# A change to a kernel

A Trainium2 kernel in Tile for eight cores. Each change is traced through the code before it is run; then its result is given, and at the end why.

## The inputs

From the reference program:

~~~python
D_MODEL = 1024
BATCH = 1
SEQ = 512
DEPTH = 1
EPS = 1e-5
GLA_HEADS = 4
GLA_DK = 128
GLA_DV = 256
GLA_RANK = 16
GLA_TAU = 16.0
GLA_CHUNK = 64
GLA_QK_DIM = GLA_HEADS * GLA_DK
GLA_V_DIM = GLA_HEADS * GLA_DV
SSD_DINNER = 2 * D_MODEL
SSD_HEADDIM = 64
SSD_HEADS = SSD_DINNER // SSD_HEADDIM
SSD_GROUPS = 4
SSD_HPG = SSD_HEADS // SSD_GROUPS
SSD_STATE = 128
SSD_CONV = 4
SSD_CONV_PAD = (1, 2)
SSD_CHUNK = 64
SSD_BC_DIM = SSD_GROUPS * SSD_STATE
SSD_CONV_DIM = SSD_DINNER + 2 * SSD_BC_DIM
N_EXPERTS = 32
TOP_K = 4
D_FF = D_MODEL
SWIGLU_LIMIT = 7.0
SWIGLU_ALPHA = 1.702
MOE_BLOCK = 128
IN_WIDTHS = (GLA_QK_DIM, GLA_QK_DIM, GLA_V_DIM, GLA_V_DIM, GLA_RANK, GLA_RANK,
             SSD_DINNER, SSD_CONV_DIM, 2 * SSD_HEADS, D_MODEL, D_MODEL)
D_IN_PROJ = sum(IN_WIDTHS)
kernel_name = 'hybrid_gla_ssd_moe_block'
_drawn_inputs = setup_float32
def setup_float32(seed: int = 0) -> dict:
    key = jax.random.key(0)
    ks = iter(jax.random.split(key, 32))
    nrm = lambda shape, scale: jax.random.normal(next(ks), shape, jnp.float32) * scale
    gain = lambda shape: 1.0 + nrm(shape, 0.02)
    L = DEPTH
    u = jax.random.uniform(next(ks), (2, L, SSD_HEADS), jnp.float32)
    dt0 = jnp.exp(u * (math.log(0.1) - math.log(0.001)) + math.log(0.001))
    dt_bias = dt0 + jnp.log(-jnp.expm1(-dt0))
    a_log = jnp.log(jax.random.uniform(next(ks), (2, L, SSD_HEADS), jnp.float32, 1.0, 16.0))
    return {
        'x': nrm((BATCH, SEQ, D_MODEL), 1.0),
        'norm_mix_g': gain((L, D_MODEL)),
        'w_in': nrm((L, D_MODEL, D_IN_PROJ), D_MODEL ** -0.5),
        'gla_fw2_f': nrm((L, GLA_RANK, GLA_QK_DIM), GLA_RANK ** -0.5),
        'gla_fb_f': nrm((L, GLA_QK_DIM), 0.1),
        'gla_fw2_b': nrm((L, GLA_RANK, GLA_QK_DIM), GLA_RANK ** -0.5),
        'gla_fb_b': nrm((L, GLA_QK_DIM), 0.1),
        'gla_norm_g': gain((L, GLA_DV)),
        'conv_w': nrm((L, SSD_CONV, SSD_CONV_DIM), SSD_CONV ** -0.5),
        'conv_b': nrm((L, SSD_CONV_DIM), 0.02),
        'dt_bias_f': dt_bias[0],
        'dt_bias_b': dt_bias[1],
        'a_log_f': a_log[0],
        'a_log_b': a_log[1],
        'ssd_d': 1.0 + nrm((L, SSD_HEADS), 0.1),
        'ssd_norm_g': gain((L, SSD_DINNER)),
        'w_up_gla': nrm((L, GLA_V_DIM, D_MODEL), GLA_V_DIM ** -0.5),
        'w_up_ssd': nrm((L, SSD_DINNER, D_MODEL), SSD_DINNER ** -0.5),
        'w_out': nrm((L, D_MODEL, D_MODEL), D_MODEL ** -0.5),
        'norm_ffn_g': gain((L, D_MODEL)),
        'w_router': nrm((L, D_MODEL, N_EXPERTS), D_MODEL ** -0.5),
        'b_router': nrm((L, N_EXPERTS), 0.01),
        'w1': nrm((L, N_EXPERTS, D_MODEL, 2 * D_FF), D_MODEL ** -0.5),
        'b1': nrm((L, N_EXPERTS, 2 * D_FF), 0.01),
        'w2': nrm((L, N_EXPERTS, D_FF, D_MODEL), D_FF ** -0.5),
        'b2': nrm((L, N_EXPERTS, D_MODEL), 0.01),
        'norm_final_g': gain((D_MODEL,)),
    }
def setup_float32(seed=0):
    import zlib
    import numpy as np
    out = dict(_drawn_inputs(seed))
    spreads = {}
    factors = {'gla_norm_g': 2.956, 'b1': 8.0, 'b2': 8.0, 'norm_final_g': 2.845}
    for name, (base, spread) in spreads.items():
        noise = np.random.default_rng([zlib.crc32(name.encode()), seed]).standard_normal(out[name].shape)
        drawn = base * np.exp(spread * noise) if base else spread * noise
        out[name] = jnp.asarray(drawn.astype(out[name].dtype))
    for name, factor in factors.items():
        out[name] = (out[name] * factor).astype(out[name].dtype)
    return out
def setup_inputs():
    return {k: jnp.asarray(v).astype(jnp.bfloat16) for k, v in setup_float32(0).items()}
~~~

## The kernel

This version passes the check below. Parts that the changes do not touch are left out, as marked.

~~~python
import numpy as np
import ml_dtypes
import concourse.bass as bass
from concourse import mybir
ACT = mybir.ActivationFunctionType
ALU = mybir.AluOpType
BF = mybir.dt.bfloat16
F32 = mybir.dt.float32
HF = mybir.dt.float16
EPS = 1e-5
EXT = 12288
GROUPS = [list(range(8))]
C8 = ("core_a", "core_b", "hbm")
C4 = ("core_a", "core_b")
def input_shard_spec():
    return {
        "gla_fw2_f": (None, None, C4),
        "gla_fw2_b": (None, None, C4),
        "gla_fb_f": (None, C4),
        "gla_fb_b": (None, C4),
        "dt_bias_f": (None, C8),
        "dt_bias_b": (None, C8),
# ... lines 23 to 61 left out
def kernel(tc, ins, outs):
# ... lines 63 to 65 left out
    pid = nc.partition_id()
    hd = pid // 2
    pidv = nc.vector.partition_id()
# ... lines 69 to 74 left out
    with st:
        cp = st.enter_context(tc.sbuf_pool(name="cp", bufs=1))
        mixst = contextlib.ExitStack()
        ov = st.enter_context(tc.sbuf_pool(name="ov", bufs=1))
        ps = st.enter_context(tc.psum_pool(name="ps", bufs=8))
        def pst(shape=(128, 512), dt=F32):
            return ps.tile(list(shape), dt, tag="ps", name="ps")
        class Reg:
            def __init__(self, base, size):
                self.cur, self.end = base, base + size
            def tile(self, shape, dt, name, **kw):
                n = int(np.prod(shape[1:])) * (4 if dt == F32 else 2)
                o = self.cur
                self.cur = o + (n + 31) // 32 * 32
                assert self.cur <= self.end, (name, self.cur, self.end)
                return ov.tile(shape, dt, name=name, offset=o)
            def ring(self, shape, dt, name, bufs):
                return [self.tile(shape, dt, name + str(i)) for i in range(bufs)]
        SL = 16384
        def slot(i, n=1):
            return Reg(i * SL, n * SL)
# ... lines 96 to 103 left out
        wt = {}
        def load_chunk(i, sl, gate=None):
            e, nm, src = chunks[i]
            t = slot(sl).tile([128, 8, 1024], BF, name="wc%d" % i)
            if gate is not None:
                g.tensor_copy(out=t[0:1, 0:8:4, 0:1], in_=gate)
            for hh in range(2):
                nc.sync.dma_start(out=t[:, hh * 4 : hh * 4 + 4, :], in_=src[:, hh * 4 : hh * 4 + 4, :])
            wt[e, nm] = t
        cb = cp.tile([128, 2048], BF, name="cb")
        cf = cp.tile([128, 168], F32, name="cf")
        identh = cp.tile([128, 128], HF, name="identh")
        nhalf = cp.tile([128, 4], F32, name="nhalf")
        g.memset(nhalf[:], -0.5)
        epsc = cp.tile([128, 1], F32, name="epsc")
        g.memset(epsc[:], EPS)
        rA = slot(2)
        x_sb = rA.tile([128, 4, 1024], BF, name="x_sb")
        xn = rA.tile([128, 4, 1024], HF, name="xn")
# ... lines 123 to 130 left out
        w_ld = rW.tile([128, 8, 40], BF, name="w_ld")
# ... lines 132 to 134 left out
        colb = cp.tile([128, 80], BF, name="colb")
        cols = cp.tile([128, 80], F32, name="cols")
        g.memset(colb[:], 0.0)
        cpos = [0]
        def col(src, n=1, parts=slice(0, 128), at=None):
            o = cpos[0] if at is None else at
            if at is None:
                cpos[0] += n
            g.dma_start(out=colb[parts, o : o + n], in_=src)
            return cols[:, o : o + n]
        p1 = lambda a: a.rearrange("(p o) -> p o", o=1)
        gmix = col(ins["norm_mix_g"][0].rearrange("(k p) -> p k", p=128), 8)
        v.tensor_copy(out=cols[:, 0:8], in_=colb[:, 0:8])
        def rsq(dst, src, n, eps, parts=128):
            v.tensor_scalar(out=dst, in0=src, scalar1=n, scalar2=eps, op0=ALU.mult, op1=ALU.add)
            w = dst.shape[-1]
            g.tensor_tensor(out=dst, in0=dst, in1=nhalf[0:parts, 0:w], op=ALU.pow)
        ss = ap.tile([128, 4], F32, name="ss")
        rstd = ap.tile([128, 4], F32, name="rstd")
        xnT = rX.tile([128, 8, 512], HF, name="xnT")
        junk = rW.tile([128, 1024], BF, name="junk")
        junk2 = rW.tile([128, 1024], BF, name="junk2")
# ... lines 157 to 173 left out
        o_ = cpos[0]
# ... lines 175 to 182 left out
        fw2 = cp.tile([32, 2, 128], BF, name="fw2")
# ... lines 184 to 188 left out
        ident = cb[:, 0:128]
        negf, negb = cb[:, 128:256], cb[:, 256:384]
        maskf, maskb = cb[:, 384:512], cb[:, 512:640]
        upper, ones = cb[:, 640:768], cb[:, 768:896]
        iota1 = cb[:, 896:1024]
        sel = cb[:, 1024:2048].rearrange("p (r m) -> p r m", r=8)
        identf = cf[:, 0:128]
        def load_w(name, off, n):
            t = rW.tile([128, 8, n], BF, name=name)
            nc.sync.dma_start(out=t[:], in_=win[0, :, bass.ds(off, n)].rearrange("(kt p) c -> p kt c", p=128))
            return t
        w_q = load_w("w_q", hd * 128, 128)
        w_k = load_w("w_k", hd * 128 + 512, 128)
        w_x = load_w("w_x", pid * 256 + 5152, 256)
        w_B = load_w("w_B", hd * 128 + 7200, 128)
        w_C = load_w("w_C", hd * 128 + 7712, 128)
        w_v = load_w("w_v", pid * 128 + 1024, 128)
        w_z = load_w("w_z", pid * 256 + 3104, 256)
        w_r = load_w("w_r", pid * 128 + 2048, 128)
        w_gg = load_w("w_gg", pid * 128 + 8288, 128)
        w_gs = load_w("w_gs", pid * 128 + 9312, 128)
        v.tensor_copy(out=cols[:, 8:12], in_=colb[:, 8:12])
        cwx = col(ins["conv_w"][0, :, bass.ds(pid * 256, 128)].rearrange("k p -> p k"), 4)
        cwx2 = col(ins["conv_w"][0, :, bass.ds(pid * 256 + 128, 128)].rearrange("k p -> p k"), 4)
        cwB = col(ins["conv_w"][0, :, bass.ds(hd * 128 + 2048, 128)].rearrange("k p -> p k"), 4)
        cwC = col(ins["conv_w"][0, :, bass.ds(hd * 128 + 2560, 128)].rearrange("k p -> p k"), 4)
        cbB = col(p1(ins["conv_b"][0, bass.ds(hd * 128 + 2048, 128)]))
        cbC = col(p1(ins["conv_b"][0, bass.ds(hd * 128 + 2560, 128)]))
        dbc = col(ins["ssd_d"][0:1, :].partition_broadcast(128), 4)
        cbx = cp.tile([1, 256], BF, name="cbx")
# ... lines 219 to 221 left out
        load_chunk(0, 0, gate=cols[0:1, c2 - 2 : c2].unsqueeze(2))
        load_chunk(1, 1)
        gng = col(ins["gla_norm_g"][0].rearrange("(c p) -> p c", p=128), 2)
        sng = col(ins["ssd_norm_g"][0].rearrange("(c p) -> p c", p=128), 16)
        gfn = col(ins["norm_ffn_g"][0].rearrange("(k p) -> p k", p=128), 8)
        c3 = cpos[0]
        wr_b = cp.tile([128, 8, 32], BF, name="wr_b")
        g.dma_start(out=wr_b[:], in_=ins["w_router"][0].rearrange("(k p) c -> p k c", p=128))
        gffn_bc = cp.tile([64, 1024], BF, name="gffn_bc")
        g.dma_start(out=gffn_bc[:], in_=ins["norm_ffn_g"][0:1, :].partition_broadcast(64))
        br_bc = cp.tile([64, 32], BF, name="br_bc")
        g.dma_start(out=br_bc[:], in_=ins["b_router"][0:1, :].partition_broadcast(64))
        x_own = cp.tile([64, 1024], BF, name="x_own")
        for q in range(4):
            g.dma_start(out=x_own[q * 16 : (q + 1) * 16, :], in_=ins["x"][0, bass.ds(pid * 16 + q * 128, 16), :])
        b2_sb = cp.tile([32, 1024], BF, name="b2_sb")
# ... lines 238 to 241 left out
        load_chunk(2, 2)
        def projT(w, c0=0, n=128):
            p_ = pst()
            for k in range(8):
                pe.matmul(p_[0:n, :], lhsT=w[:, k, c0 : c0 + n], rhs=xnT[:, k, :], start=(k == 0), stop=(k == 7))
            return p_
        p_ld = projT(w_ld, 0, 40)
        lrT = ap.tile([32, 512], HF, name="lrT")
        v.tensor_copy(out=lrT[:], in_=p_ld[0:32, :])
        R8 = slice(32, 40)
        ea = ap.tile([128, 1], F32, name="ea")
        s.activation(out=ea[R8, :], in_=dts[R8, 1:2], func=ACT.Exp)
        rw = rS.tile([128, 7, 512], F32, name="rw")
        LA, A_, B_, T1, T2, T3, DT = range(7)
        PC, T4 = T1, T2
        tinyc = ap.tile([128, 1], F32, name="tinyc")
        g.memset(tinyc[:], 1e-18)
        onec = ap.tile([128, 1], F32, name="onec")
        v.memset(onec[:], 1.0)
        def R(k):
            return rw[R8, k, :]
# ... lines 263 to 273 left out
        PA = ap.tile([128, 512], BF, name="PA")
        PB = ap.tile([128, 512], BF, name="PB")
# ... lines 276 to 286 left out
        rf = ap.tile([128, 12], F32, name="rf")
# ... lines 288 to 293 left out
        bd = ap.tile([128, 8, 4], F32, name="bd")
        v.tensor_tensor(out=bd[R8], in0=cf[R8, 128:160].rearrange("p (r i) -> p r i", r=8), in1=rf[R8, 8:12].unsqueeze(1).to_broadcast([8, 8, 4]), op=ALU.mult)
        th_r = ap.ring([128, 512], F32, "th", 2)
        thc = [0]
        def silu2(dst, p_):
            th = th_r[thc[0] % 2]
            thc[0] += 1
            w = p_.shape[-1]
            s.activation(out=th[:, 0:w], in_=p_, func=ACT.Tanh, scale=0.5)
            v.scalar_tensor_tensor(out=dst, in0=th[:, 0:w], scalar=1.0, in1=p_, op0=ALU.add, op1=ALU.mult)
        q_ps = projT(w_q)
        qT = ap.tile([128, 512], HF, name="qT")
        s.activation(out=qT[:], in_=q_ps[:], func=ACT.Copy, scale=128.0 ** -0.5)
        k_ps = projT(w_k)
        kT = ap.tile([128, 512], HF, name="kT")
        v.tensor_copy(out=kT[:], in_=k_ps[:])
        gw = rX.tile([128, 4, 512], F32, name="gw")
        bc_ = ap.tile([128, 2, 2, 8], F32, name="bc_")
        cum = []
        for d, fb in ((0, fbf), (1, fbb)):
# ... lines 314 to 326 left out
            for sg, c in ((0, 1.0 / 16), (1, -1.0 / 16)):
                v.tensor_scalar(out=bc_[:, d, sg, 0:4], in0=Lt[:, 64::128], scalar1=c, scalar2=None, op0=ALU.mult)
                o0 = 127 if d == 0 else 128
                v.tensor_scalar(out=bc_[:, d, sg, 4:7], in0=Lt[:, o0 : o0 + 257 : 128], scalar1=c, scalar2=None, op0=ALU.mult)
        rC = Reg(ap.cur, 8192)
        xp = ap.tile([128, 4, 516], HF, name="xp")
        g.memset(xp[:, :, 0:1], 0.0)
        g.memset(xp[:, :, 513:516], 0.0)
        for n, (w, c0) in enumerate(((w_x, 0), (w_x, 128), (w_B, 0), (w_C, 0))):
            p_ = projT(w, c0)
            if n % 2 == 0:
                s.copy(out=xp[:, n, 1:513], in_=p_[:])
            else:
                v.tensor_copy(out=xp[:, n, 1:513], in_=p_[:])
        dg = ap.tile([128, 4, 4, 128], BF, name="dg")
        for n, cw in enumerate((cwx, cwx2, cwB, cwC)):
            for k in range(4):
                v.tensor_scalar(out=dg[:, n, k, :], in0=ident, scalar1=cw[:, k : k + 1], scalar2=None, op0=ALU.mult)
        p_r = pst()
        onesf = ap.tile([128, 128], F32, name="onesf")
        v.memset(onesf[:], 1.0)
        pe.matmul(p_r[:, 0:32], lhsT=onesf[R8, :], rhs=bd[R8].rearrange("p r i -> p (r i)"), start=True, stop=True)
        arefB = ap.tile([128, 8, 4], F32, name="arefB")
        v.tensor_copy(out=arefB[:].rearrange("p r i -> p (r i)"), in_=p_r[:, 0:32])
        p_t = pst()
# ... lines 352 to 355 left out
        alT = ap.tile([128, 4, 8], F32, name="alT")
        beT = ap.tile([128, 4, 4, 8], F32, name="beT")
# ... lines 358 to 360 left out
        for I in range(4):
# ... lines 362 to 369 left out
        BC = ap.tile([128, 2, 512], HF, name="BC")
        xb_ = ap.tile([128, 512], F32, name="xb_")
# ... lines 372 to 377 left out
        CBs = ap.tile([128, 4, 512], HF, name="CBs")
        for J in range(4):
            p_ = pst()
            pe.matmul(p_[:], lhsT=BC[:, 0, J * 128 : (J + 1) * 128], rhs=BC[:, 1, :], start=True, stop=True)
            s.mul(out=CBs[:, J, :], in_=p_[:], mul=0.125)
        v_ps = pst()
        for t in range(4):
            for k in range(8):
                pe.matmul(v_ps[:, t * 128 : (t + 1) * 128], lhsT=xnT[:, k, t * 128 : (t + 1) * 128], rhs=w_v[:, k, :], start=(k == 0), stop=(k == 7))
        v_sb = ap.tile([128, 4, 128], HF, name="v_sb")
        v.tensor_copy(out=v_sb[:].rearrange("p t c -> p (t c)"), in_=v_ps[:])
        xs2 = ap.tile([128, 4, 256], HF, name="xs2")
        for t2 in range(2):
            p_ = pst()
            for t in (2 * t2, 2 * t2 + 1):
                c0 = (t % 2) * 256
                pe.matmul(p_[:, c0 : c0 + 256], lhsT=ones[0:1, :], rhs=cbx[0:1, :], start=True, stop=False)
# ... lines 395 to 399 left out
        qd = ap.tile([128, 2, 512], BF, name="qd")
        kd = ap.tile([128, 2, 512], BF, name="kd")
        qo = ap.tile([128, 2, 3, 128], HF, name="qo")
        ko = ap.tile([128, 2, 768], HF, name="ko")
        kofs = {}
        for d in range(2):
            L = cum[d]
# ... lines 407 to 415 left out
            for n in range(3):
                I = n + 1 if d == 0 else n
# ... lines 418 to 427 left out
        Wd = rC.tile([128, 4, 512], BF, name="Wd")
        es_r = ap.ring([128, 512], BF, "es", 4)
        for h in range(4):
            es = []
            for d, ng in ((0, negf), (1, negb)):
# ... lines 433 to 441 left out
                es.append(e_)
            v.tensor_tensor(out=es[0][:], in0=es[0][:], in1=es[1][:], op=ALU.add)
            for I in range(4):
                v.tensor_tensor(out=Wd[:, h, I * 128 : I * 128 + 128], in0=es[0][:, I * 128 : I * 128 + 128], in1=CBs[:, I, I * 128 : I * 128 + 128], op=ALU.mult)
        zs = ap.tile([128, 4, 256], HF, name="zs")
        for t2 in range(2):
            p_ = pst()
            for t in (2 * t2, 2 * t2 + 1):
                c0 = (t % 2) * 256
                for k in range(8):
                    pe.matmul(p_[:, c0 : c0 + 256], lhsT=xnT[:, k, t * 128 : (t + 1) * 128], rhs=w_z[:, k, :], start=(k == 0), stop=(k == 7))
            silu2(zs[:, 2 * t2 : 2 * t2 + 2, :].rearrange("p t c -> p (t c)"), p_[:])
        pl = cp.tile([128, 4, 512], HF, name="pl")
        r_ps = projT(w_r)
        silu2(pl[:, 2, :], r_ps[:])
        for n, w in enumerate((w_gg, w_gs)):
            p_ = projT(w)
            s.activation(out=pl[:, n, :], in_=p_[:], func=ACT.Tanh, scale=0.5)
        S_sb = ap.tile([128, 4, 512], HF, name="S_sb")
# ... lines 461 to 465 left out
        dm = ap.tile([128, 2, 512], HF, name="dm")
# ... lines 467 to 484 left out
        w_us = slot(3, 2).tile([128, 16, 1024], BF, name="w_us")
        w_ug = slot(5).tile([128, 8, 1024], BF, name="w_ug")
        w_o = slot(6).tile([128, 8, 1024], BF, name="w_o")
        for hh in range(2):
            nc.sync.dma_start(out=w_ug[:, hh * 4 : hh * 4 + 4, :], in_=ins["w_up_gla"][0].rearrange("(k p) c -> p k c", p=128)[:, hh * 4 : hh * 4 + 4, :])
        o_ps = pst()
        for J in range(4):
            pe.matmul(o_ps[:], lhsT=v_sb[:, J, :], rhs=S_sb[:, J, :], start=(J == 0), stop=(J == 3))
        s.copy(out=pl[:, 3, :], in_=o_ps[:])
        plx = cp.tile([128, 8, 4, 64], HF, name="plx")
        with tc.collective(replica_groups=GROUPS, shared_outs=[plx[:]], sems=1) as cc:
            inc = 0
            for c in range(4):
                inc += cc.remote_dma_broadcast_einops(plx[:, :, c, :], pl[:, c, :], remote_sem=cc.sems[0], rearrange="R P (q S p) -> S P R (q p)", sizes=dict(q=4, p=16))
            cc.wait_inc(cc.sems[0], inc, acquire=[plx[:]])
        for hh in range(4):
            nc.sync.dma_start(out=w_us[:, hh * 4 : hh * 4 + 4, :], in_=ins["w_up_ssd"][0].rearrange("(k p) c -> p k c", p=128)[:, hh * 4 : hh * 4 + 4, :])
        for hh in range(2):
            nc.sync.dma_start(out=w_o[:, hh * 4 : hh * 4 + 4, :], in_=ins["w_out"][0].rearrange("(k p) c -> p k c", p=128)[:, hh * 4 : hh * 4 + 4, :])
        h4 = lambda a: a.rearrange("p j (h c) -> p j h c", h=4)
        xbt = ap.tile([128, 2, 6, 256], BF, name="xbt")
        xofs = {}
        for d in range(2):
            off = 0
            for n in range(3):
                I = n + 1 if d == 0 else n
# ... lines 511 to 520 left out
        Dx = ap.tile([128, 4, 4, 64], BF, name="Dx")
        dbf = ap.tile([128, 4], F32, name="dbf")
# ... lines 523 to 527 left out
        y2h = rC.tile([128, 4, 256], HF, name="y2h")
        for I in range(4):
# ... lines 530 to 540 left out
            for d in ds_:
# ... lines 542 to 546 left out
                )
                v.tensor_tensor(out=y1[:], in0=y1[:], in1=ya[:, d].rearrange("p h c -> p (h c)"), op=ALU.add)
            v.tensor_tensor(out=y2h[:, I, :], in0=y1[:], in1=zs[:, I, :], op=ALU.mult)
        yT = cp.tile([128, 2, 512], HF, name="yT")
        for c in range(2):
            p_ = pst((128, 512), HF)
            for I in range(4):
                pe.transpose(p_[:, I * 128 : (I + 1) * 128], y2h[:, I, c * 128 : (c + 1) * 128], identh[:])
            if c == 0:
                s.copy(out=yT[:, c, :], in_=p_[:])
            else:
                v.tensor_copy(out=yT[:, c, :], in_=p_[:])
        yx = cp.tile([128, 8, 2, 64], HF, name="yx")
        with tc.collective(replica_groups=GROUPS, shared_outs=[yx[:]], sems=1) as cc:
            inc = 0
            for c in range(2):
                inc += cc.remote_dma_broadcast_einops(yx[:, :, c, :], yT[:, c, :], remote_sem=cc.sems[0], rearrange="R P (q S p) -> S P R (q p)", sizes=dict(q=4, p=16))
            cc.wait_inc(cc.sems[0], inc, acquire=[yx[:]])
        bp = Reg(8 * SL, 3 * SL + EXT)
        bq = Reg(10 * SL, SL + EXT)
        def norm_rst(sq, n, scale, name):
            p_ = pst()
            for i in range(n):
                pe.matmul(p_[:, 0:256], lhsT=ones, rhs=sq[:, :, i, :], start=(i == 0), stop=(i == n - 1))
            r_ = rG.tile([128, 256], F32, name=name)
            s.activation(out=r_[:], in_=p_[:, 0:256], func=ACT.Ln, scale=scale, bias=epsc[:, 0:1])
            s.activation(out=r_[:], in_=r_[:], func=ACT.Exp, scale=-0.5)
            return r_
        sqo = rG.tile([128, 512], BF, name="sqo")
        o_in = plx[:, :, 3, :]
        g8 = lambda a: a.rearrange("p (r t) -> p r t", r=8)
        s.activation(out=g8(sqo[:]), in_=o_in, func=ACT.Square)
        rso = norm_rst(sqo[:].rearrange("p (g h t) -> p g h t", g=4, h=2), 2, 1.0 / 256, "rso")
        og = rG.tile([128, 8, 64], F32, name="og")
        og16 = rG.tile([128, 8, 64], HF, name="og16")
# ... lines 582 to 588 left out
        m1 = rG.tile([128, 8, 64], F32, name="m1")
        v.scalar_tensor_tensor(out=m1[:], in0=plx[:, :, 0, :], scalar=1.0, in1=g8(pg[:]), op0=ALU.add, op1=ALU.mult)
        sqy = bq.tile([128, 1024], BF, name="sqy")
        s.activation(out=sqy[:], in_=yx[:].rearrange("p r c t -> p (r c t)"), func=ACT.Square)
        rsy = norm_rst(sqy[:].rearrange("p (g h t) -> p g h t", g=4, h=4), 4, 0.25 / 512, "rsy")
        yg = bq.tile([128, 16, 64], F32, name="yg")
        yg16 = bq.tile([128, 16, 64], HF, name="yg16")
        v.tensor_tensor(out=yg[:], in0=yx[:].rearrange("p r c t -> p (r c) t"), in1=sng.unsqueeze(2).to_broadcast([128, 16, 64]), op=ALU.mult)
        v.tensor_tensor(out=yg16[:].rearrange("p (g h) t -> p g h t", h=4), in0=yg[:].rearrange("p (g h) t -> p g h t", h=4), in1=rsy[:].rearrange("p (g t) -> p g t", g=4).unsqueeze(2).to_broadcast([128, 4, 4, 64]), op=ALU.mult)
        load_chunk(3, 7, gate=yx[0:1, 0, 0:2, 0:1])
        pp = pst()
        for m in range(8):
            for k in range(16):
                pe.matmul(pp[:, m * 64 : (m + 1) * 64], lhsT=w_us[:, k, m * 128 : (m + 1) * 128], rhs=yg16[:, k, :], start=(k == 0), stop=(k == 15))
        m2 = bq.tile([128, 8, 64], F32, name="m2")
        mx = bp.tile([128, 8, 64], HF, name="mx")
        v.scalar_tensor_tensor(out=m2[:], in0=plx[:, :, 1, :], scalar=1.0, in1=g8(pp[:]), op0=ALU.add, op1=ALU.mult)
        v.tensor_tensor(out=mx[:], in0=m1[:], in1=m2[:], op=ALU.add)
        load_chunk(4, 3)
        b1_sb = bp.tile([128, 2048], BF, name="b1_sb")
        for e in range(4):
            g.dma_start(out=b1_sb[32 * e : 32 * e + 1, :], in_=ins["b1"][0, e : e + 1, :])
        gfin_bc = bp.tile([64, 1024], BF, name="gfin_bc")
        g.dma_start(out=gfin_bc[:], in_=ins["norm_final_g"][:].rearrange("(o d) -> o d", o=1).partition_broadcast(64))
        h = bp.tile([64, 1024], F32, name="h")
        for n in range(2):
            p_ = pst()
            for r in range(8):
                pe.matmul(p_[0:64, :], lhsT=mx[:, r, :], rhs=w_o[:, r, n * 512 : (n + 1) * 512], start=(r == 0), stop=(r == 7))
            v.scalar_tensor_tensor(out=h[:, n * 512 : (n + 1) * 512], in0=p_[0:64, :], scalar=0.5, in1=x_own[:, n * 512 : (n + 1) * 512], op0=ALU.mult, op1=ALU.add)
        hs = bp.tile([64, 8], F32, name="hs")
        jk = bp.tile([64, 1024], BF, name="jk")
        s.activation(out=jk[:], in_=h[:], func=ACT.Square, accum_out=hs[:, 0:1])
        rsq(hs[:, 1:2], hs[:, 0:1], 1.0 / 1024, EPS, 64)
        pay = bp.tile([64, 1056], HF, name="pay")
        v.scalar_tensor_tensor(out=pay[:, 0:1024], in0=h[:], scalar=hs[:, 1:2], in1=gffn_bc[:], op0=ALU.mult, op1=ALU.mult)
        wr = bq.tile([128, 8, 32], F32, name="wr")
        v.tensor_tensor(out=wr[:], in0=wr_b[:], in1=gfn.unsqueeze(2).to_broadcast([128, 8, 32]), op=ALU.mult)
        hT = bq.tile([128, 8, 64], F32, name="hT")
        p_ = pst()
        for k in range(8):
            pe.transpose(p_[:, k * 64 : (k + 1) * 64], h[:, k * 128 : (k + 1) * 128], identf[0:64, 0:64])
        v.tensor_copy(out=hT[:].rearrange("p k t -> p (k t)"), in_=p_[:])
        p_l = pst()
        for k in range(8):
            pe.matmul(p_l[0:64, 0:32], lhsT=hT[:, k, :], rhs=wr[:, k, :], start=(k == 0), stop=(k == 7))
        lg = bq.tile([64, 32], F32, name="lg")
        v.scalar_tensor_tensor(out=lg[:], in0=p_l[0:64, 0:32], scalar=hs[:, 1:2], in1=br_bc[:], op0=ALU.mult, op1=ALU.add)
        m8 = bp.tile([64, 8], F32, name="m8")
        v.max(out=m8[:], in_=lg[:])
        nmx = bp.tile([64, 1], F32, name="nmx")
        v.tensor_scalar(out=nmx[:], in0=m8[:, 0:1], scalar1=-1.0, scalar2=None, op0=ALU.mult)
        el = bq.tile([64, 32], F32, name="el")
        s.activation(out=el[:], in_=lg[:], func=ACT.Exp, bias=nmx[:, 0:1])
        v.scalar_tensor_tensor(out=el[:], in0=lg[:], scalar=m8[:, 3:4], in1=el[:], op0=ALU.is_ge, op1=ALU.mult, accum_out=hs[:, 2:3])
        v.reciprocal(out=hs[:, 3:4], in_=hs[:, 2:3])
        v.tensor_scalar(out=pay[:, 1024:1056], in0=el[:], scalar1=hs[:, 3:4], scalar2=None, op0=ALU.mult)
        p_ = pst((128, 512), HF)
        pe.transpose(p_[0:32, 0:64], pay[:, 1024:1056], identh[0:64, 0:64])
        gT = bp.tile([32, 64], HF, name="gT")
        v.tensor_copy(out=gT[:], in_=p_[0:32, 0:64])
        rE = Reg(bp.cur, 8448)
        ev = bp.tile([128, 4, 1056], HF, name="ev")
        with tc.collective(replica_groups=GROUPS, shared_outs=[ev[:]], sems=1) as cc:
            inc = cc.remote_dma_broadcast_einops(ev[:], pay[:], remote_sem=cc.sems[0], repeat="R (q p) f -> S (R p) q f", sizes=dict(q=4))
            cc.wait_inc(cc.sems[0], inc, acquire=[ev[:]])
        Gl = bp.tile([128, 4, 4], HF, name="Gl")
        v.tensor_copy(out=Gl[:], in_=ev[:, :, bass.ds(pidv * 4 + 1024, 4)])
        M = bp.tile([128, 4, 4], HF, name="M")
        v.tensor_scalar(out=M[:], in0=Gl[:], scalar1=0.0, scalar2=None, op0=ALU.is_gt)
        load_chunk(5, 4, gate=M[0:1, 0:2, 0:1])
        load_chunk(6, 5, gate=M[0:1, 0:2, 0:1])
        load_chunk(7, 6, gate=M[0:1, 0:2, 0:1])
        p_p = pst()
# ... lines 663 to 666 left out
        pm = bp.tile([128, 16], F32, name="pm")
        v.scalar_tensor_tensor(out=pm[:], in0=p_p[:, 0:16], scalar=1.0, in1=Mf, op0=ALU.add, op1=ALU.mult)
        P = bp.tile([128, 4, 4, 128], HF, name="P")
# ... lines 670 to 672 left out
        xg = bp.tile([128, 8, 512], HF, name="xg")
        for k in range(8):
            p_ = pst()
            for q in range(4):
                pe.matmul(p_[:], lhsT=ev[:, q, k * 128 : (k + 1) * 128], rhs=P[:, q].rearrange("p e s -> p (e s)"), start=(q == 0), stop=(q == 3))
            if k % 2 == 0:
                v.tensor_copy(out=xg[:, k, :], in_=p_[:])
            else:
                s.copy(out=xg[:, k, :], in_=p_[:])
        p_g = pst()
        for e in range(4):
            for q in range(4):
                pe.matmul(p_g[:, e : e + 1], lhsT=P[:, q, e, :], rhs=Gl[:, q, e : e + 1], start=(q == 0), stop=(q == 3))
        gs = bp.tile([128, 4], F32, name="gs")
        v.tensor_scalar(out=gs[:], in0=p_g[:, 0:4], scalar1=0.5, scalar2=None, op0=ALU.mult)
        PT = bp.tile([128, 4, 512], HF, name="PT")
        for e in range(4):
            p_ = pst((128, 512), HF)
            for q in range(4):
                pe.transpose(p_[:, q * 128 : (q + 1) * 128], P[:, q, e, :], identh[:])
            s.copy(out=PT[:, e, :], in_=p_[:])
        act_r = bp.ring([128, 8, 128], HF, "act", 2)
        gt_r = rE.ring([128, 512], HF, "gt", 2)
        ln_r = rE.ring([128, 512], HF, "ln", 2)
        tht_r = rE.ring([128, 512], HF, "tht", 2)
        Yg = bp.tile([128, 4, 1024], HF, name="Yg")
        for e in range(4):
            act = act_r[e % 2]
            for m in range(2):
                pgt, pln = pst(), pst()
                for half, p_ in (("a", pgt), ("b", pln)):
                    for f in range(4):
                        c = (m * 4 + f) * 128
                        o_ = p_[:, f * 128 : (f + 1) * 128]
                        for k in range(8):
                            pe.matmul(o_, lhsT=wt[e, half][:, k, c : c + 128], rhs=xg[:, k, e * 128 : (e + 1) * 128], start=(k == 0), stop=False)
                        cc_ = c + (1024 if half == "b" else 0)
                        pe.matmul(o_, lhsT=b1_sb[32 * e : 32 * e + 1, cc_ : cc_ + 128], rhs=ones[32 * e : 32 * e + 1, :], start=False, stop=True)
                gt, ln, th = gt_r[m], ln_r[m], tht_r[m]
                v.tensor_scalar(out=gt[:], in0=pgt[:], scalar1=7.0, scalar2=-60000.0, op0=ALU.min, op1=ALU.max)
                s.activation(out=th[:], in_=gt[:], func=ACT.Tanh, scale=0.851)
                v.tensor_scalar(out=ln[:], in0=pln[:], scalar1=7.0, scalar2=-7.0, op0=ALU.min, op1=ALU.max)
                v.scalar_tensor_tensor(out=gt[:], in0=th[:], scalar=1.0, in1=gt[:], op0=ALU.add, op1=ALU.mult)
                v.scalar_tensor_tensor(out=act[:, m * 4 : m * 4 + 4, :].rearrange("p f s -> p (f s)"), in0=ln[:], scalar=1.0, in1=gt[:], op0=ALU.add, op1=ALU.mult)
            for n in range(2):
# ... lines 718 to 728 left out
        part = tail.tile([128, 4, 1024], HF, name="part")
# ... lines 730 to 738 left out
        rv = tail.tile([64, 8, 1024], HF, name="rv")
        with tc.collective(replica_groups=GROUPS, shared_outs=[rv[:]], sems=1) as cc:
            inc = cc.remote_dma_broadcast_einops(rv[:], part[:], remote_sem=cc.sems[0], rearrange="R (S p) q f -> S (q p) R f", sizes=dict(q=4))
            cc.wait_inc(cc.sems[0], inc, acquire=[rv[:]])
        t2 = slot(6)
        jk = t2.tile([64, 1024], BF, name="jk2")
        fin = t2.tile([64, 1024], F32, name="fin")
# ... lines 746 to 754 left out
        fo = t2.tile([64, 1024], BF, name="fo")
        v.scalar_tensor_tensor(out=fo[:], in0=fin[:], scalar=hs[:, 5:6], in1=gfin_bc[:], op0=ALU.mult, op1=ALU.mult)
        fall = tail.tile([128, 4, 1024], BF, name="fall")
        with tc.collective(replica_groups=GROUPS, shared_outs=[fall[:]], sems=1) as cc:
            inc = cc.remote_dma_broadcast_einops(fall[:], fo[:], remote_sem=cc.sems[0], repeat="R (q p) f -> S (R p) q f", sizes=dict(q=4))
            cc.wait_inc(cc.sems[0], inc, acquire=[fall[:]])
        for q in range(4):
            (nc.sync if q % 2 == 0 else nc.scalar).dma_start(out=out[0, q * 128 : (q + 1) * 128, :], in_=fall[:, q, :])
~~~

## The check

Each version is built for the chip and then run in the instruction-level simulator with its race detector on. The run must end, and the outputs must be finite and agree with the reference within bounds. A version can fail by a data race, a semaphore race, a deadlock, NaN or inf, wrong values, a read of memory that it has not written, or a refusal by the build. The simulator fills memory that was never written with NaN and refuses most reads of bytes that still belong to an earlier tile. Tile gives a tile its slot at its first write; tiles of one tag take their slots in the order in which the code first writes them, while other ready work may be reordered; a deadlock over slots is found when the kernel is built. The race detector takes semaphore waits and drains, with what follows from them, as order. Queue order serves between TensorE's matmuls and transposes, except in the row-tile case below; on another engine it does not order a compute instruction's write after an earlier compute instruction's read, whatever the distance. It also counts as data races, when nothing orders them, two engines on one PSUM bank and 32-partition quadrant, reads included; two matmuls from different row tiles of one tiling mode into one bank and quadrant; and two Pool instructions in which different Q7 cores both read or both write the same 16 partitions, the cores being counted from each operand's start partition. A wait on an engine's compute instruction covers its earlier compute instructions. Most reads of SBUF or PSUM bytes last written under another tensor's name are refused, padding included.

## Change 1, to the kernel above

~~~diff
--- before.py
+++ after.py
@@ -203,10 +203,10 @@
         w_B = load_w("w_B", hd * 128 + 7200, 128)
         w_C = load_w("w_C", hd * 128 + 7712, 128)
         w_v = load_w("w_v", pid * 128 + 1024, 128)
-        w_z = load_w("w_z", pid * 256 + 3104, 256)
         w_r = load_w("w_r", pid * 128 + 2048, 128)
         w_gg = load_w("w_gg", pid * 128 + 8288, 128)
         w_gs = load_w("w_gs", pid * 128 + 9312, 128)
+        w_z = load_w("w_z", pid * 256 + 3104, 256)
         v.tensor_copy(out=cols[:, 8:12], in_=colb[:, 8:12])
         cwx = col(ins["conv_w"][0, :, bass.ds(pid * 256, 128)].rearrange("k p -> p k"), 4)
         cwx2 = col(ins["conv_w"][0, :, bass.ds(pid * 256 + 128, 128)].rearrange("k p -> p k"), 4)
@@ -227,8 +227,6 @@
         c3 = cpos[0]
         wr_b = cp.tile([128, 8, 32], BF, name="wr_b")
         g.dma_start(out=wr_b[:], in_=ins["w_router"][0].rearrange("(k p) c -> p k c", p=128))
-        gffn_bc = cp.tile([64, 1024], BF, name="gffn_bc")
-        g.dma_start(out=gffn_bc[:], in_=ins["norm_ffn_g"][0:1, :].partition_broadcast(64))
         br_bc = cp.tile([64, 32], BF, name="br_bc")
         g.dma_start(out=br_bc[:], in_=ins["b_router"][0:1, :].partition_broadcast(64))
         x_own = cp.tile([64, 1024], BF, name="x_own")
@@ -239,7 +237,6 @@
         g.tensor_copy(out=cols[:, c2:c3], in_=colb[:, c2:c3])
         g.tensor_scalar(out=gng, in0=gng, scalar1=0.5, scalar2=None, op0=ALU.mult)
         g.tensor_scalar(out=sng, in0=sng, scalar1=0.5, scalar2=None, op0=ALU.mult)
-        load_chunk(2, 2)
         def projT(w, c0=0, n=128):
             p_ = pst()
             for k in range(8):
@@ -338,6 +335,26 @@
                 s.copy(out=xp[:, n, 1:513], in_=p_[:])
             else:
                 v.tensor_copy(out=xp[:, n, 1:513], in_=p_[:])
+        v_ps = pst()
+        for t in range(4):
+            for k in range(8):
+                pe.matmul(v_ps[:, t * 128 : (t + 1) * 128], lhsT=xnT[:, k, t * 128 : (t + 1) * 128], rhs=w_v[:, k, :], start=(k == 0), stop=(k == 7))
+        v_sb = ap.tile([128, 4, 128], HF, name="v_sb")
+        v.tensor_copy(out=v_sb[:].rearrange("p t c -> p (t c)"), in_=v_ps[:])
+        pl = cp.tile([128, 4, 512], HF, name="pl")
+        r_ps = projT(w_r)
+        silu2(pl[:, 2, :], r_ps[:])
+        for n, w in enumerate((w_gg, w_gs)):
+            p_ = projT(w)
+            s.activation(out=pl[:, n, :], in_=p_[:], func=ACT.Tanh, scale=0.5)
+        zs = ap.tile([128, 4, 256], HF, name="zs")
+        for t2 in range(2):
+            p_ = pst()
+            for t in (2 * t2, 2 * t2 + 1):
+                c0 = (t % 2) * 256
+                for k in range(8):
+                    pe.matmul(p_[:, c0 : c0 + 256], lhsT=xnT[:, k, t * 128 : (t + 1) * 128], rhs=w_z[:, k, :], start=(k == 0), stop=(k == 7))
+            silu2(zs[:, 2 * t2 : 2 * t2 + 2, :].rearrange("p t c -> p (t c)"), p_[:])
         dg = ap.tile([128, 4, 4, 128], BF, name="dg")
         for n, cw in enumerate((cwx, cwx2, cwB, cwC)):
             for k in range(4):
@@ -380,12 +397,6 @@
             p_ = pst()
             pe.matmul(p_[:], lhsT=BC[:, 0, J * 128 : (J + 1) * 128], rhs=BC[:, 1, :], start=True, stop=True)
             s.mul(out=CBs[:, J, :], in_=p_[:], mul=0.125)
-        v_ps = pst()
-        for t in range(4):
-            for k in range(8):
-                pe.matmul(v_ps[:, t * 128 : (t + 1) * 128], lhsT=xnT[:, k, t * 128 : (t + 1) * 128], rhs=w_v[:, k, :], start=(k == 0), stop=(k == 7))
-        v_sb = ap.tile([128, 4, 128], HF, name="v_sb")
-        v.tensor_copy(out=v_sb[:].rearrange("p t c -> p (t c)"), in_=v_ps[:])
         xs2 = ap.tile([128, 4, 256], HF, name="xs2")
         for t2 in range(2):
             p_ = pst()
@@ -443,20 +454,6 @@
             v.tensor_tensor(out=es[0][:], in0=es[0][:], in1=es[1][:], op=ALU.add)
             for I in range(4):
                 v.tensor_tensor(out=Wd[:, h, I * 128 : I * 128 + 128], in0=es[0][:, I * 128 : I * 128 + 128], in1=CBs[:, I, I * 128 : I * 128 + 128], op=ALU.mult)
-        zs = ap.tile([128, 4, 256], HF, name="zs")
-        for t2 in range(2):
-            p_ = pst()
-            for t in (2 * t2, 2 * t2 + 1):
-                c0 = (t % 2) * 256
-                for k in range(8):
-                    pe.matmul(p_[:, c0 : c0 + 256], lhsT=xnT[:, k, t * 128 : (t + 1) * 128], rhs=w_z[:, k, :], start=(k == 0), stop=(k == 7))
-            silu2(zs[:, 2 * t2 : 2 * t2 + 2, :].rearrange("p t c -> p (t c)"), p_[:])
-        pl = cp.tile([128, 4, 512], HF, name="pl")
-        r_ps = projT(w_r)
-        silu2(pl[:, 2, :], r_ps[:])
-        for n, w in enumerate((w_gg, w_gs)):
-            p_ = projT(w)
-            s.activation(out=pl[:, n, :], in_=p_[:], func=ACT.Tanh, scale=0.5)
         S_sb = ap.tile([128, 4, 512], HF, name="S_sb")
         df = [pst(), pst()]
         for d in range(2):
@@ -486,7 +483,11 @@
         w_ug = slot(5).tile([128, 8, 1024], BF, name="w_ug")
         w_o = slot(6).tile([128, 8, 1024], BF, name="w_o")
         for hh in range(2):
+            nc.sync.dma_start(out=w_o[:, hh * 4 : hh * 4 + 4, :], in_=ins["w_out"][0].rearrange("(k p) c -> p k c", p=128)[:, hh * 4 : hh * 4 + 4, :])
+        for hh in range(2):
             nc.sync.dma_start(out=w_ug[:, hh * 4 : hh * 4 + 4, :], in_=ins["w_up_gla"][0].rearrange("(k p) c -> p k c", p=128)[:, hh * 4 : hh * 4 + 4, :])
+        for hh in range(4):
+            nc.sync.dma_start(out=w_us[:, hh * 4 : hh * 4 + 4, :], in_=ins["w_up_ssd"][0].rearrange("(k p) c -> p k c", p=128)[:, hh * 4 : hh * 4 + 4, :])
         o_ps = pst()
         for J in range(4):
             pe.matmul(o_ps[:], lhsT=v_sb[:, J, :], rhs=S_sb[:, J, :], start=(J == 0), stop=(J == 3))
@@ -497,10 +498,6 @@
             for c in range(4):
                 inc += cc.remote_dma_broadcast_einops(plx[:, :, c, :], pl[:, c, :], remote_sem=cc.sems[0], rearrange="R P (q S p) -> S P R (q p)", sizes=dict(q=4, p=16))
             cc.wait_inc(cc.sems[0], inc, acquire=[plx[:]])
-        for hh in range(4):
-            nc.sync.dma_start(out=w_us[:, hh * 4 : hh * 4 + 4, :], in_=ins["w_up_ssd"][0].rearrange("(k p) c -> p k c", p=128)[:, hh * 4 : hh * 4 + 4, :])
-        for hh in range(2):
-            nc.sync.dma_start(out=w_o[:, hh * 4 : hh * 4 + 4, :], in_=ins["w_out"][0].rearrange("(k p) c -> p k c", p=128)[:, hh * 4 : hh * 4 + 4, :])
         h4 = lambda a: a.rearrange("p j (h c) -> p j h c", h=4)
         xbt = ap.tile([128, 2, 6, 256], BF, name="xbt")
         xofs = {}
@@ -547,6 +544,20 @@
                 )
                 v.tensor_tensor(out=y1[:], in0=y1[:], in1=ya[:, d].rearrange("p h c -> p (h c)"), op=ALU.add)
             v.tensor_tensor(out=y2h[:, I, :], in0=y1[:], in1=zs[:, I, :], op=ALU.mult)
+        xoT = cp.tile([128, 512], BF, name="xoT")
+        p_ = pst((128, 512), BF)
+        for k in range(8):
+            pe.transpose(p_[:, k * 64 : (k + 1) * 64], x_own[:, k * 128 : (k + 1) * 128], ident[0:64, 0:64])
+        v.tensor_copy(out=xoT[:], in_=p_[:])
+        b1r = cp.tile([64, 128], BF, name="b1r")
+        g.dma_start(out=b1r[:], in_=ins["b1"][0].rearrange("e (f p) -> (e f) p", p=128))
+        b1c = cp.tile([128, 4, 16], F32, name="b1c")
+        p_ = pst((128, 512), BF)
+        pe.transpose(p_[:, 0:64], b1r[:], ident[0:64, 0:64])
+        v.tensor_copy(out=b1c[:].rearrange("p e f -> p (e f)"), in_=p_[:, 0:64])
+        v.tensor_scalar(out=b1c[:, :, 8:16], in0=b1c[:, :, 8:16], scalar1=1.0, scalar2=None, op0=ALU.add)
+        wr = cp.tile([128, 8, 32], F32, name="wr")
+        v.tensor_tensor(out=wr[:], in0=wr_b[:], in1=gfn.unsqueeze(2).to_broadcast([128, 8, 32]), op=ALU.mult)
         yT = cp.tile([128, 2, 512], HF, name="yT")
         for c in range(2):
             p_ = pst((128, 512), HF)
@@ -572,6 +583,7 @@
             s.activation(out=r_[:], in_=p_[:, 0:256], func=ACT.Ln, scale=scale, bias=epsc[:, 0:1])
             s.activation(out=r_[:], in_=r_[:], func=ACT.Exp, scale=-0.5)
             return r_
+        s.preload_act_table_set("natural_log_exp_and_others")
         sqo = rG.tile([128, 512], BF, name="sqo")
         o_in = plx[:, :, 3, :]
         g8 = lambda a: a.rearrange("p (r t) -> p r t", r=8)
@@ -595,6 +607,7 @@
         yg16 = bq.tile([128, 16, 64], HF, name="yg16")
         v.tensor_tensor(out=yg[:], in0=yx[:].rearrange("p r c t -> p (r c) t"), in1=sng.unsqueeze(2).to_broadcast([128, 16, 64]), op=ALU.mult)
         v.tensor_tensor(out=yg16[:].rearrange("p (g h) t -> p g h t", h=4), in0=yg[:].rearrange("p (g h) t -> p g h t", h=4), in1=rsy[:].rearrange("p (g t) -> p g t", g=4).unsqueeze(2).to_broadcast([128, 4, 4, 64]), op=ALU.mult)
+        load_chunk(2, 2, gate=yx[0:1, 0, 0:2, 0:1])
         load_chunk(3, 7, gate=yx[0:1, 0, 0:2, 0:1])
         pp = pst()
         for m in range(8):
@@ -605,33 +618,31 @@
         v.scalar_tensor_tensor(out=m2[:], in0=plx[:, :, 1, :], scalar=1.0, in1=g8(pp[:]), op0=ALU.add, op1=ALU.mult)
         v.tensor_tensor(out=mx[:], in0=m1[:], in1=m2[:], op=ALU.add)
         load_chunk(4, 3)
-        b1_sb = bp.tile([128, 2048], BF, name="b1_sb")
-        for e in range(4):
-            g.dma_start(out=b1_sb[32 * e : 32 * e + 1, :], in_=ins["b1"][0, e : e + 1, :])
         gfin_bc = bp.tile([64, 1024], BF, name="gfin_bc")
         g.dma_start(out=gfin_bc[:], in_=ins["norm_final_g"][:].rearrange("(o d) -> o d", o=1).partition_broadcast(64))
-        h = bp.tile([64, 1024], F32, name="h")
-        for n in range(2):
-            p_ = pst()
-            for r in range(8):
-                pe.matmul(p_[0:64, :], lhsT=mx[:, r, :], rhs=w_o[:, r, n * 512 : (n + 1) * 512], start=(r == 0), stop=(r == 7))
-            v.scalar_tensor_tensor(out=h[:, n * 512 : (n + 1) * 512], in0=p_[0:64, :], scalar=0.5, in1=x_own[:, n * 512 : (n + 1) * 512], op0=ALU.mult, op1=ALU.add)
-        hs = bp.tile([64, 8], F32, name="hs")
-        jk = bp.tile([64, 1024], BF, name="jk")
-        s.activation(out=jk[:], in_=h[:], func=ACT.Square, accum_out=hs[:, 0:1])
-        rsq(hs[:, 1:2], hs[:, 0:1], 1.0 / 1024, EPS, 64)
-        pay = bp.tile([64, 1056], HF, name="pay")
-        v.scalar_tensor_tensor(out=pay[:, 0:1024], in0=h[:], scalar=hs[:, 1:2], in1=gffn_bc[:], op0=ALU.mult, op1=ALU.mult)
-        wr = bq.tile([128, 8, 32], F32, name="wr")
-        v.tensor_tensor(out=wr[:], in0=wr_b[:], in1=gfn.unsqueeze(2).to_broadcast([128, 8, 32]), op=ALU.mult)
+        p_h = pst()
+        for m in range(8):
+            for k in range(8):
+                pe.matmul(p_h[:, m * 64 : (m + 1) * 64], lhsT=w_o[:, k, m * 128 : (m + 1) * 128], rhs=mx[:, k, :], start=(k == 0), stop=(k == 7))
         hT = bq.tile([128, 8, 64], F32, name="hT")
-        p_ = pst()
+        hTf = hT[:].rearrange("p k t -> p (k t)")
+        v.scalar_tensor_tensor(out=hTf, in0=p_h[:], scalar=0.5, in1=xoT[:], op0=ALU.mult, op1=ALU.add)
+        sqh = bq.tile([128, 8, 64], BF, name="sqh")
+        s.activation(out=sqh[:].rearrange("p k t -> p (k t)"), in_=hTf, func=ACT.Square)
+        p_t = [pst(), pst()]
         for k in range(8):
-            pe.transpose(p_[:, k * 64 : (k + 1) * 64], h[:, k * 128 : (k + 1) * 128], identf[0:64, 0:64])
-        v.tensor_copy(out=hT[:].rearrange("p k t -> p (k t)"), in_=p_[:])
+            pe.transpose(p_t[k // 4][0:64, (k % 4) * 128 : (k % 4) * 128 + 128], hT[:, k, :], identf)
         p_l = pst()
         for k in range(8):
+            pe.matmul(p_l[0:64, 32:33], lhsT=sqh[:, k, :], rhs=ones[:, 0:1], start=(k == 0), stop=(k == 7))
+        for k in range(8):
             pe.matmul(p_l[0:64, 0:32], lhsT=hT[:, k, :], rhs=wr[:, k, :], start=(k == 0), stop=(k == 7))
+        hs = bp.tile([64, 8], F32, name="hs")
+        s.activation(out=hs[:, 0:1], in_=p_l[0:64, 32:33], func=ACT.Ln, scale=1.0 / 1024, bias=epsc[0:64, 0:1])
+        s.activation(out=hs[:, 1:2], in_=hs[:, 0:1], func=ACT.Exp, scale=-0.5)
+        pay = bp.tile([64, 1024], HF, name="pay")
+        s.activation(out=pay[:, 0:512], in_=p_t[0][0:64, :], func=ACT.Copy, scale=hs[:, 1:2])
+        v.tensor_scalar(out=pay[:, 512:1024], in0=p_t[1][0:64, :], scalar1=hs[:, 1:2], scalar2=None, op0=ALU.mult)
         lg = bq.tile([64, 32], F32, name="lg")
         v.scalar_tensor_tensor(out=lg[:], in0=p_l[0:64, 0:32], scalar=hs[:, 1:2], in1=br_bc[:], op0=ALU.mult, op1=ALU.add)
         m8 = bp.tile([64, 8], F32, name="m8")
@@ -642,18 +653,25 @@
         s.activation(out=el[:], in_=lg[:], func=ACT.Exp, bias=nmx[:, 0:1])
         v.scalar_tensor_tensor(out=el[:], in0=lg[:], scalar=m8[:, 3:4], in1=el[:], op0=ALU.is_ge, op1=ALU.mult, accum_out=hs[:, 2:3])
         v.reciprocal(out=hs[:, 3:4], in_=hs[:, 2:3])
-        v.tensor_scalar(out=pay[:, 1024:1056], in0=el[:], scalar1=hs[:, 3:4], scalar2=None, op0=ALU.mult)
+        payg = bp.tile([64, 32], HF, name="payg")
+        v.tensor_scalar(out=payg[:], in0=el[:], scalar1=hs[:, 3:4], scalar2=None, op0=ALU.mult)
+        rE = Reg(bp.cur, 8192)
+        ev = bp.tile([128, 4, 1024], HF, name="ev")
+        eg = bp.tile([128, 4, 32], HF, name="eg")
+        with tc.collective(replica_groups=GROUPS, shared_outs=[ev[:], eg[:]], sems=2) as cc:
+            inc = cc.remote_dma_broadcast_einops(ev[:], pay[:], remote_sem=cc.sems[0], repeat="R (q p) f -> S (R p) q f", sizes=dict(q=4))
+            inc2 = cc.remote_dma_broadcast_einops(eg[:], payg[:], remote_sem=cc.sems[1], repeat="R (q p) f -> S (R p) q f", sizes=dict(q=4))
+            cc.wait_inc(cc.sems[1], inc2, acquire=[eg[:]])
+            cc.wait_inc(cc.sems[0], inc, acquire=[ev[:]])
+        h = bp.tile([64, 1024], F32, name="h")
+        s.copy(out=h[:, 0:512], in_=p_t[0][0:64, :])
+        v.tensor_copy(out=h[:, 512:1024], in_=p_t[1][0:64, :])
         p_ = pst((128, 512), HF)
-        pe.transpose(p_[0:32, 0:64], pay[:, 1024:1056], identh[0:64, 0:64])
+        pe.transpose(p_[0:32, 0:64], payg[:], identh[0:64, 0:64])
         gT = bp.tile([32, 64], HF, name="gT")
-        v.tensor_copy(out=gT[:], in_=p_[0:32, 0:64])
-        rE = Reg(bp.cur, 8448)
-        ev = bp.tile([128, 4, 1056], HF, name="ev")
-        with tc.collective(replica_groups=GROUPS, shared_outs=[ev[:]], sems=1) as cc:
-            inc = cc.remote_dma_broadcast_einops(ev[:], pay[:], remote_sem=cc.sems[0], repeat="R (q p) f -> S (R p) q f", sizes=dict(q=4))
-            cc.wait_inc(cc.sems[0], inc, acquire=[ev[:]])
+        s.copy(out=gT[:], in_=p_[0:32, 0:64])
         Gl = bp.tile([128, 4, 4], HF, name="Gl")
-        v.tensor_copy(out=Gl[:], in_=ev[:, :, bass.ds(pidv * 4 + 1024, 4)])
+        v.tensor_copy(out=Gl[:], in_=eg[:, :, bass.ds(pidv * 4, 4)])
         M = bp.tile([128, 4, 4], HF, name="M")
         v.tensor_scalar(out=M[:], in0=Gl[:], scalar1=0.0, scalar2=None, op0=ALU.is_gt)
         load_chunk(5, 4, gate=M[0:1, 0:2, 0:1])
@@ -671,14 +689,15 @@
             for e in range(4):
                 v.tensor_scalar(out=P[:, q, e, :], in0=iota1, scalar1=pm[:, q * 4 + e : q * 4 + e + 1], scalar2=None, op0=ALU.is_equal)
         xg = bp.tile([128, 8, 512], HF, name="xg")
+        p_x = [pst() for _ in range(8)]
+        for q in range(4):
+            for k in range(8):
+                pe.matmul(p_x[k][:], lhsT=ev[:, q, k * 128 : (k + 1) * 128], rhs=P[:, q].rearrange("p e s -> p (e s)"), start=(q == 0), stop=(q == 3))
         for k in range(8):
-            p_ = pst()
-            for q in range(4):
-                pe.matmul(p_[:], lhsT=ev[:, q, k * 128 : (k + 1) * 128], rhs=P[:, q].rearrange("p e s -> p (e s)"), start=(q == 0), stop=(q == 3))
             if k % 2 == 0:
-                v.tensor_copy(out=xg[:, k, :], in_=p_[:])
+                v.tensor_scalar(out=xg[:, k, :], in0=p_x[k][:], scalar1=gfn[:, k : k + 1], scalar2=None, op0=ALU.mult)
             else:
-                s.copy(out=xg[:, k, :], in_=p_[:])
+                s.activation(out=xg[:, k, :], in_=p_x[k][:], func=ACT.Copy, scale=gfn[:, k : k + 1])
         p_g = pst()
         for e in range(4):
             for q in range(4):
@@ -692,7 +711,7 @@
                 pe.transpose(p_[:, q * 128 : (q + 1) * 128], P[:, q, e, :], identh[:])
             s.copy(out=PT[:, e, :], in_=p_[:])
         act_r = bp.ring([128, 8, 128], HF, "act", 2)
-        gt_r = rE.ring([128, 512], HF, "gt", 2)
+        gt_r = rE.ring([128, 512], F32, "gt", 2)
         ln_r = rE.ring([128, 512], HF, "ln", 2)
         tht_r = rE.ring([128, 512], HF, "tht", 2)
         Yg = bp.tile([128, 4, 1024], HF, name="Yg")
@@ -705,15 +724,17 @@
                         c = (m * 4 + f) * 128
                         o_ = p_[:, f * 128 : (f + 1) * 128]
                         for k in range(8):
-                            pe.matmul(o_, lhsT=wt[e, half][:, k, c : c + 128], rhs=xg[:, k, e * 128 : (e + 1) * 128], start=(k == 0), stop=False)
-                        cc_ = c + (1024 if half == "b" else 0)
-                        pe.matmul(o_, lhsT=b1_sb[32 * e : 32 * e + 1, cc_ : cc_ + 128], rhs=ones[32 * e : 32 * e + 1, :], start=False, stop=True)
+                            pe.matmul(o_, lhsT=wt[e, half][:, k, c : c + 128], rhs=xg[:, k, e * 128 : (e + 1) * 128], start=(k == 0), stop=(k == 7))
                 gt, ln, th = gt_r[m], ln_r[m], tht_r[m]
-                v.tensor_scalar(out=gt[:], in0=pgt[:], scalar1=7.0, scalar2=-60000.0, op0=ALU.min, op1=ALU.max)
+                for f in range(4):
+                    fb = slice(f * 128, (f + 1) * 128)
+                    v.tensor_scalar(out=gt[:, fb], in0=pgt[:, fb], scalar1=b1c[:, e, m * 4 + f : m * 4 + f + 1], scalar2=7.0, op0=ALU.add, op1=ALU.min)
                 s.activation(out=th[:], in_=gt[:], func=ACT.Tanh, scale=0.851)
-                v.tensor_scalar(out=ln[:], in0=pln[:], scalar1=7.0, scalar2=-7.0, op0=ALU.min, op1=ALU.max)
+                for f in range(4):
+                    fb = slice(f * 128, (f + 1) * 128)
+                    v.tensor_scalar(out=ln[:, fb], in0=pln[:, fb], scalar1=b1c[:, e, 8 + m * 4 + f : 9 + m * 4 + f], scalar2=8.0, op0=ALU.add, op1=ALU.min)
                 v.scalar_tensor_tensor(out=gt[:], in0=th[:], scalar=1.0, in1=gt[:], op0=ALU.add, op1=ALU.mult)
-                v.scalar_tensor_tensor(out=act[:, m * 4 : m * 4 + 4, :].rearrange("p f s -> p (f s)"), in0=ln[:], scalar=1.0, in1=gt[:], op0=ALU.add, op1=ALU.mult)
+                v.scalar_tensor_tensor(out=act[:, m * 4 : m * 4 + 4, :].rearrange("p f s -> p (f s)"), in0=ln[:], scalar=-6.0, in1=gt[:], op0=ALU.max, op1=ALU.mult)
             for n in range(2):
                 p_ = pst()
                 for f in range(8):
~~~

### Trace

1. Hunks in diff order.
 - `w_z` load moves after `w_gs` (sync queue, `rW` offsets).
 - `gffn_bc` and its DMA go (cp).
 - `load_chunk(2, 2)` goes from the early place.
 - The `v_ps`/`v_sb`, `pl`/`r_ps`/gate and `zs` blocks move up between `xp` and `dg` (tag "ps"; `ap` offsets).
 - `w_o` and `w_us` loads move before the first collective (slots 3, 4, 6).
 - New `xoT`, `b1r`, `b1c`; `wr` moves to cp.
 - An activation table preload is added; `load_chunk(2, 2, gate=...)` comes after `yg16`.
 - The router front is rewritten: `p_h`, `hT`, `sqh`, `p_t`, `p_l`, `hs`, `pay`.
 - The payload splits into `pay`/`payg` and `ev`/`eg` with two semaphores; `h` is formed later.
 - `xg` uses eight `p_x` tiles and scales by `gfn`.
 - The expert loop takes biases from `b1c`; `gt` becomes F32.

2. `w_z` load order. Each `load_w` makes a tile of its own in `rW`. The four tiles take 4096, 2048, 2048, 2048 bytes in either order, so the total is unchanged. The consumers name their tiles, so the move changes arrival time and the `rW` offsets.

3. `gffn_bc`. Does any reader remain? Its printed reader was the `pay` multiply, now replaced by a scale without the gain. The gain returns in `xg` as `gfn[:, k : k + 1]`, the per-partition column for feature k*128+p. xg[:, k] has exactly those features on its partitions. The router uses `wr`, which already contains `gfn`. The algebra agrees.

4. Moved projections, PSUM and operands. `v_ps` has four 8-step groups in one bank, each closed before the next starts, on disjoint columns. `silu2` uses `th_r`, which is made before this place, and `w_z`, `w_r`, `w_gg`, `w_gs` are already loaded. No operand is missing.

5. Moved projections, SBUF offsets. `ap` is a bump allocator: `o = self.cur`, `self.cur = o + (n + 31) // 32 * 32`. Just before `xp` stands `rC = Reg(ap.cur, 8192)`, a second allocator over the bytes that `ap` hands out next. Call that offset 0.
 Before the change: `xp` is 4*516*2 = 4128 bytes, 0..4128; `dg` is 4*4*128*2 = 4096, 4128..8224. So `rC`, 0..8192, lay over `xp` and `dg` only, the conv operands.
 After the change: `xp` 0..4128; `v_sb` 4*128*2 = 1024, 4128..5152; `pl` is in cp and takes nothing here; `zs` 4*256*2 = 2048, 5152..7200; `dg` 7200..11296. `rC` now lies over `xp`, `v_sb`, `zs` and the first 992 bytes of `dg`.

6. Who uses `rC`? First `Wd = rC.tile([128, 4, 512], BF...)`: 4096 bytes, 0..4096, inside `xp`. The conv stage, whose detailed lines are left out, reads `xp`, and that stage comes before `Wd` is written. This overlay is the same as before and is unaffected.
 Next `y2h = rC.tile([128, 4, 256], HF...)`: 2048 bytes, 4096..6144. It covers the last 32 bytes of `xp`, all of `v_sb`, and `zs` bytes 5152..6144, which are `zs[:, 0, :]` and most of `zs[:, 1, :]`.

7. Does `v_sb` end before `y2h` begins? Its printed readers are the `o_ps` matmuls, which come before the first collective, and `y2h` is written after. That part only adds an ordering.

8. Does `zs` end before `y2h` begins? The line is `v.tensor_tensor(out=y2h[:, I, :], in0=y1[:], in1=zs[:, I, :], op=ALU.mult)`.
 I=0: this is the first write of `y2h`, so the tile must take 4096..6144 here; the instruction itself reads `zs[:, 0, :]` at 5152..5664.
 I=1: it reads `zs` at 5664..6176 and writes `y2h` at 4608..5120.
 I=3: it reads `zs` at 6688..7200, the last read of `zs`.
 `zs` therefore cannot be released until all four multiplies have finished, while `y2h` cannot receive its bytes until `zs` is released. The first multiply waits for a release that depends on itself and on three later writes into the same `y2h`.

9. Could the byte ranges rescue it? I=2 writes 5120..5632, where `zs[:, 0]` is already consumed, and I=3 writes 5632..6144, over `zs[:, 1]`. Byte by byte the values would even come out right. But a tile takes its place whole at its first write and an earlier tile gives its place up after all its accessors, so that finer order is not available. If ownership passed without waiting, the I=1 read of `zs` would instead be a read of bytes belonging to another tile. The release cycle comes first.

10. Remaining places. The `w_us` and `w_o` destinations keep their slots. What `ap`, `rW` and `rX` occupy is in lines left out, so whether slots 3, 4 and 6 hold `v_sb` or `S_sb`, still to be read by `o_ps`, is not settled.

11. `xoT`: eight bf16 transposes of [64,128] into [128,64], 512 columns, 1 KiB of one bank, with output dtype equal to input dtype; the Trainium skill's PSUM page lets a transpose write the input dtype, and even contiguous runs land properly. `b1r` is 4*16 = 64 rows of 128, as the four-expert loop implies. `b1c` columns 0..7 are gate and 8..15 linear plus 1.

12. Router front. `p_l` column 32 is one closed group, then columns 0..31 start another; per the PSUM page `first_mm` clears bits, not data, so column 32 survives. `p_t` holds two [64,512] F32 tiles, all of a bank's columns. `hs` by Ln then Exp(-0.5) is the inverse root with EPS.

13. Eight `p_x` tiles with `bufs=8`. Earlier tiles, `p_t` included, have their readers (`pay`, `h`) before `p_x`, none depending on it. `p_g` waits for the `xg` read of a `p_x` tile, which does not depend on `p_g`. No cycle.

14. Experts. `rE` takes 2*2048 + 2*1024 + 2*1024 = 8192, its exact size, over `ev` of 4*1024*2 = 8192, whose last readers are the `xg` matmuls. `min(x+b+1, 8)` then `max(-6)` equals the clip to ±7 plus 1. F32 `gt` makes the old -60000 floor unnecessary against half-precision overflow.

15. Weighing. Step 8 is certain on every schedule: the new `ap` order puts `zs` under `y2h`, and the first `y2h` write needs a release that its own read of `zs` holds back. It should be found as the kernel is built, before any value exists. A refused read of another tile's bytes is the less likely form. The open question of step 10 ranks below. The forecast is a deadlock.

Verdict before the run: it deadlocks (chance of passing: 4 in 100).

### Result

The version deadlocked.

~~~text
concourse.bass_interp.DeadlockException: Deadlock detected!
Tile wc8_1642 (needed by I-1643, InstDMACopy from kernel.py::111) is waiting for a slot of tag 'offset=0 bytes=16384 bufs=1 align_bytes=32' of pool 'ov' (bufs=1); all of that tag's slots are held by wc0_248.
Tile wc9_1645 (needed by I-1646, InstDMACopy from kernel.py::111) is waiting for a slot of tag 'offset=16384 bytes=16384 bufs=1 align_bytes=32' of pool 'ov' (bufs=1); all of that tag's slots are held by wc1_252.
Tile y11_859 (needed by I-883, InstTensorTensor from kernel.py::537) is waiting for a slot of tag 'offset=129504 bytes=1024 bufs=1 align_bytes=32' of pool 'ov' (bufs=1); live tiles on the bytes of that tag's free slots: zs_482.
Tile y2h_860 (needed by I-873, InstTensorTensor from kernel.py::546) is waiting for a slot of tag 'offset=130528 bytes=2048 bufs=1 align_bytes=32' of pool 'ov' (bufs=1); live tiles on the bytes of that tag's free slots: zs_482.
Tile wc4_1192 (needed by I-1193, InstDMACopy from kernel.py::111) is waiting for a slot of tag 'offset=49152 bytes=16384 bufs=1 align_bytes=32' of pool 'ov' (bufs=1); live tiles on the bytes of that tag's free slots: w_us_810.
If the tiles on a line above must be live at the same time, raise bufs= for their tag or give some of them another tag.
If tiles on the same bytes must be live at the same time, give one of them other bytes, for example with offset= or a larger ring window.
Core 0, ins I-885, InstTensorTensor from kernel.py::545 deadlocked waiting for instruction I-883, InstTensorTensor from kernel.py::537 to complete in instruction I-885
Core 0, ins I-887, InstTensorTensor from kernel.py::545 deadlocked waiting for instruction I-885, InstTensorTensor from kernel.py::545 to complete in instruction I-887
Core 0, ins I-888, InstTensorTensor from kernel.py::546 deadlocked waiting for instruction I-887, InstTensorTensor from kernel.py::545 to complete in instruction I-888
[cut]
~~~

## Trying a fix

Step 8 found the cycle: `y2h_860` at 130528 waits for `zs_482`, as does `y11_859` at 129504. These offsets put `y2h` at 6144..8192 of `rC`, not step 6's 4096..6144. Putting `dg` beside `xp` also clears `v_sb`.

~~~diff
--- before.py
+++ after.py
@@ -328,4 +328,5 @@
         rC = Reg(ap.cur, 8192)
         xp = ap.tile([128, 4, 516], HF, name="xp")
+        dg = ap.tile([128, 4, 4, 128], BF, name="dg")
         g.memset(xp[:, :, 0:1], 0.0)
         g.memset(xp[:, :, 513:516], 0.0)
@@ -356,5 +357,4 @@
                     pe.matmul(p_[:, c0 : c0 + 256], lhsT=xnT[:, k, t * 128 : (t + 1) * 128], rhs=w_z[:, k, :], start=(k == 0), stop=(k == 7))
             silu2(zs[:, 2 * t2 : 2 * t2 + 2, :].rearrange("p t c -> p (t c)"), p_[:])
-        dg = ap.tile([128, 4, 4, 128], BF, name="dg")
         for n, cw in enumerate((cwx, cwx2, cwB, cwC)):
             for k in range(4):
~~~

With `xp` at 0..4128 and `dg` at 4128..8224, the 8192 bytes of `rC` again cover only conv operands. `v_sb` starts at 8224 and `zs` at 9248. The `ap` total and every later `ap` offset stay as in the failing version, so no space is added. The other waiting tiles appear to follow from the stalled `y2h`. The remaining risk is a fault in the rewritten router, split payload or experts, which never ran; the printed arithmetic there holds. Chance of passing: 85 in 100.

The patched version passed the check.

The run confirms that moving the `dg` allocation cures the deadlock for the check; the patched version was not run on a chip. The whole change stays and no order is added. "These offsets put `y2h` at 6144..8192" states a guess as fact: it needs the base of `rC`, likely from a left-out draw of the `y1` buffers. No run tested the rewritten router, split payload or experts alone. The printed code shows no further place to mend.

## Why change 1 failed

The rule, from the check text and the message, is that a tile's first write gets its bytes only when earlier tiles on them are released, and release waits for their last readers. Before the change, everything drawn from `rC` lay over `xp` and `dg`. Their readers stand in left-out lines; those are likely the convolution alone, which does not depend on the tiles that later took their bytes. After the change `zs` lies there too. The multiplies at line 546 are its readers and the writers of `y2h`, so the first of them waits for a release that needs itself. The wait of `y11` on `zs` closes a second cycle, which does not follow from the stalled `y2h`: by the messages I-888, a multiply at line 546, waits through I-887 and I-885 for I-883, which needs `y11`, and `zs` is not released before that multiply has read it.

On a chip. The build stops while the instructions are being ordered, so no program exists and nothing reaches a chip.

The trace in hindsight. The forecast was right, and step 8 decided it through the real `zs`/`y2h` cycle. False numbers, counted from the base that is likely if two `y1` buffers of 1024 bytes follow `Wd`:
- Step 6: "4096..6144" should be 6144..8192, over `zs` bytes 6144..7200 and 992 bytes of `dg`; it covers no byte of `xp` or `v_sb`.
- Step 8: at I=0 the tile takes 6144..8192, not "4096..6144", and I=1 "writes `y2h` at 4608..5120" should be 6656..7168.
- Step 9: "the values would even come out right" is false. I=0 writes 6144..6656, over the last 32 bytes of `zs[:, 1, :]` and part of `zs[:, 2, :]` (6176..6688) before their reads. Its writes for I=2 and I=3, "5120..5632" and "5632..6144", should be 7168..7680 and 7680..8192, so I=3 does not lie over `zs[:, 1]`.

Steps 6 to 9 guessed that nothing left out drew from `rC` between `Wd` and `y2h`, so the wait of `y11` on `zs` was missed. The patched version keeps the early `w_us` and `w_o` loads, which settles step 10's doubt under the check.

To carry over. When a change adds, moves or resizes a tile allocation on bytes that a second region also hands out, recompute which tiles lie under each tile drawn from that region, and check that no use of the earlier tile is, or waits for, the first write of the later tile on its bytes.
